# A change to a kernel

A Trainium2 kernel in Tile. Each change is traced through the code before it is run; then its result is given, and at the end why.

## The inputs

From the reference program:

~~~python
D_MODEL = 2048
BATCH = 1
SEQ = 256
DEPTH = 1
MEM_LEN = 256
MIX_W = D_MODEL
LRU_W = MIX_W // 4
LRU_BLOCKS = 4
LRU_CONV = 4
LRU_C = 8.0
ML_W = 3 * MIX_W // 8
ML_HEADS = 4
ML_DH = ML_W // ML_HEADS
ML_QKV_BLOCK = 4
ML_CONV = 4
ML_CHUNK = 128
MO_W = MIX_W - LRU_W - ML_W
MO_HEADS = 6
MO_DH = MO_W // MO_HEADS
MOBA_BLOCK = 256
MOBA_TOPK = 3
MOBA_Q_CHUNK = 16
XA_HEADS = 4
XA_DH = 128
XA_W = XA_HEADS * XA_DH
RMS_EPS = 1e-6
LN_EPS = 1e-5
NEG_INF = -1e30
SPLIT_SIZES = (LRU_W, LRU_W, ML_W, ML_W, ML_W, ML_HEADS, ML_HEADS, MO_W, MO_W, MO_W, MO_W)
IN_COLS = sum(SPLIT_SIZES)
SPLIT_POINTS = tuple(int(v) for v in np.cumsum(SPLIT_SIZES)[:-1])
kernel_name = "hybrid_lru_mlstm_moba_block"
~~~

The reference program's inputs, by name, type and shape:

~~~text
x: float32 [1, 256, 2048]
mem: float32 [1, 256, 2048]
mix_norm_g: float32 [1, 2048]
w_in: float32 [1, 2048, 6408]
lru_conv_w: float32 [1, 4, 512]
lru_conv_b: float32 [1, 512]
lru_wa: float32 [1, 4, 128, 128]
lru_ba: float32 [1, 512]
lru_wx: float32 [1, 4, 128, 128]
lru_bx: float32 [1, 512]
lru_lambda: float32 [1, 512]
ml_conv_w: float32 [1, 4, 768]
ml_conv_b: float32 [1, 768]
ml_wq: float32 [1, 192, 4, 4]
ml_wk: float32 [1, 192, 4, 4]
ml_wv: float32 [1, 192, 4, 4]
ml_bi: float32 [1, 4]
ml_bf: float32 [1, 4]
ml_norm_g: float32 [1, 768]
w_out: float32 [1, 2048, 2048]
xa_norm_g: float32 [1, 2048]
mem_norm_g: float32 [1, 2048]
xa_wq: float32 [1, 2048, 512]
xa_wkv: float32 [1, 2048, 1024]
xa_wo: float32 [1, 512, 2048]
final_norm_g: float32 [2048]
~~~

## The kernel

This version passes the check below. Parts that the changes do not touch are left out, as marked.

~~~python
from collections import deque
from contextlib import ExitStack
import concourse.bass as bass
import concourse.tile as tile
from concourse import mybir
from concourse._compat import with_exitstack
from concourse.masks import make_identity
F32 = mybir.dt.float32
F32R = mybir.dt.float32r
AF = mybir.ActivationFunctionType
OP = mybir.AluOpType
AX = mybir.AxisListType
PSUM = bass.MemoryType.PSUM
T = 256
D = 2048
NK = D // 128
ML_DH = 192
RMS_EPS = 1e-6
LN_EPS = 1e-5
SLOPES = [0.25, 0.0625, 0.015625, 0.00390625, 0.5, 0.125]
DH_SCALE = 128 ** -0.5
ML_SCALE = ML_DH ** -0.5
O_LX, O_LZ, O_U, O_O, O_Z, O_IF, O_Q, O_K, O_V, O_MZ = (
    0, 512, 1024, 1792, 2560, 3328, 3336, 4104, 4872, 5640)
def _cols(*starts):
    return [(s, 128) for s in starts]
def _t(off, *tiles):
    return [off + 128 * i for i in tiles]
GROUPS = [
# ... lines 30 to 61 left out
VEC = [("mix_g", 16), ("xa_g", 16), ("mem_g", 16), ("cw", 16), ("cb", 4), ("ba", 4), ("bx", 4),
       ("lam", 4), ("mcw", 24), ("mcb", 6), ("ng", 6), ("wq", 24), ("wk", 96), ("wv", 24), ("bif", 8)]
VO = {}
# ... lines 65 to 68 left out
NV = _n
def _chunks():
    out, off = [], 0
    for g, (name, mat, kind, act, cols) in enumerate(GROUPS):
        n = sum(c for _, c in cols)
        nk = 4 if mat == "xa_wo" else NK
        kc = 4 if n <= 256 else 2
        for j in range(nk // kc):
            out.append((g, j, kc, n, off))
            off += kc * 128 * n
    return out, off
CHUNKS, WS_SIZE = _chunks()
@with_exitstack
def kernel_body(ctx: ExitStack, tc: tile.TileContext, xT, memT, x, mem, ws, vec_d, lw_d, fg_d, out):
    nc = tc.nc
    V, S, P, G = nc.vector, nc.scalar, nc.tensor, nc.gpsimd
    cst = ctx.enter_context(tc.tile_pool(name="cst", bufs=1))
    acts = ctx.enter_context(tc.tile_pool(name="acts", bufs=8))
    wraw = ctx.enter_context(tc.tile_pool(name="wraw", bufs=4))
    whl = ctx.enter_context(tc.tile_pool(name="whl", bufs=6))
    wk = ctx.enter_context(tc.tile_pool(name="wk", bufs=1))
    bdp = ctx.enter_context(tc.tile_pool(name="bdp", bufs=2))
    sm = ctx.enter_context(tc.tile_pool(name="sm", bufs=1))
    selp = ctx.enter_context(tc.tile_pool(name="selp", bufs=1))
    accp = ctx.enter_context(tc.tile_pool(name="accp", bufs=4, space=PSUM))
    psp = ctx.enter_context(tc.tile_pool(name="psp", bufs=4, space=PSUM))
    ctx.enter_context(tc.manual_schedule())
    RAW_BUFS, SPLIT_AHEAD, WARM = 4, 4, 4
    nps = [0]
    def ps():
        nps[0] += 1
        return psp.tile([128, 512], F32, tag="ps", name=f"ps{nps[0]}")
    def big(tag, *shape):
        n = 1
        for s in shape:
            n *= s
        t = wk.tile([128, 1556], F32, tag=f"w{tag}", name=f"w{tag}")
        v = t[:, :n]
        if len(shape) == 2:
            v = v.rearrange("p (a b) -> p a b", a=shape[0])
        elif len(shape) == 3:
            v = v.rearrange("p (a b c) -> p a b c", a=shape[0], b=shape[1])
        return v
    def small(name, *shape):
        t = sm.tile([128, *shape], F32, name=name, tag=name)
        return t
    def tt(out, a, b, op):
        V.tensor_tensor(out, a, b, op)
    def stt(out, a, s, b, op0, op1):
        V.scalar_tensor_tensor(out, a, s, b, op0=op0, op1=op1)
    raw, hi_w, lo_w = {}, {}, {}
    vec = cst.tile([128, NV], F32, name="vec")
    def vc(name, i, n=1):
        return vec[:, VO[name] + i:VO[name] + i + n]
    def load(i, part=(0, 1)):
# ... lines 124 to 126 left out
        if i not in raw:
            raw[i] = wraw.tile([128, 1024], F32, tag="raw", name=f"raw{i}")
# ... lines 129 to 136 left out
    def split(i, part=(0, 1)):
# ... lines 138 to 143 left out
        else:
            h = whl.tile([128, 1024], F32R, tag="wh", name=f"wh{i}")
            l = whl.tile([128, 1024], F32R, tag="wl", name=f"wl{i}")
# ... lines 147 to 164 left out
    def act_pair(which, j):
        a = acts.tile([128, 2, 2, 256], F32R, tag="y" if which in "ym" else "x", name=f"a_{which}{j}")
        act_all[which][j] = a
        act_hi[which][j], act_lo[which][j] = a[:, :, 0, :], a[:, :, 1, :]
        return act_hi[which][j], act_lo[which][j]
    staged = {}
    def stage_load(which, src, j, part=(0, 2)):
        k0, k1 = part
        if j % 3 == 0 and k0 == 0:
            staged["big"] = big({"x": (5, 6, 7), "m": (5, 6, 9)}[which][j // 3], 3, 2, 256)
        t = staged["big"][:, j % 3]
        staged[which, j] = t
        nc.sync.dma_start(t[:, k0:k1], src[:, 2 * j + k0:2 * j + k1, :])
    def stage_split(which, gname, j, part=(0, 2)):
        t = staged[which, j]
        h, l = act_pair(which, j) if part[0] == 0 else (act_hi[which][j], act_lo[which][j])
        for kk in range(*part):
            gk = vc(gname, 2 * j + kk)
            if which == "x" and j < 1:
                V.tensor_scalar(h[:, kk, :], t[:, kk, :], gk, None, op0=OP.mult)
            else:
                S.activation(h[:, kk, :], t[:, kk, :], AF.Copy, scale=gk)
            stt(l[:, kk, :], t[:, kk, :], gk, h[:, kk, :].bitcast(F32), OP.mult, OP.subtract)
    def split_pair(which, j, src):
        h, l = act_pair(which, j)
        src = src.rearrange("p (a b) -> p a b", a=2)
        S.activation(h, src, AF.Copy)
        tt(l, src, h.bitcast(F32), OP.subtract)
    acc = {}
    def mm(i):
# ... lines 195 to 197 left out
        if j == 0:
            acc[g] = [accp.tile([128, 512], F32, tag="acc", name=f"acc_{name}{b}") for b in range(2)]
        a = acc[g]
        for kk in range(kc):
# ... lines 202 to 204 left out
            if kind == "C":
                both = act_all[act][k // 2][:, k % 2, :, :].rearrange("p a b -> p (a b)")
                for m in range(2):
                    sl = slice(kk * n + m * 128, kk * n + m * 128 + 128)
                    P.matmul(a[m], h[:, sl], both, start=first, stop=False, skip_group_check=True)
                    P.matmul(a[m][:, :256], l[:, sl], xh, start=False, stop=last, skip_group_check=True)
            elif kind == "W":
                mv_h, mv_l = xh, xl
                for m in range(n // 128):
                    o = a[m // 2][:, (m % 2) * 256:(m % 2) * 256 + 256]
                    sl = slice(kk * n + m * 128, kk * n + m * 128 + 128)
                    P.matmul(o, h[:, sl], mv_h, start=first and m % 2 == 0, stop=False, skip_group_check=True)
                    P.matmul(o, h[:, sl], mv_l, start=False, stop=False, skip_group_check=True)
                    if i:
                        P.matmul(o, l[:, sl], mv_h, start=False, stop=last, skip_group_check=True)
                for m in range(n // 128 if i == 0 else 0):
                    o = a[m // 2][:, (m % 2) * 256:(m % 2) * 256 + 256]
                    sl = slice(kk * n + m * 128, kk * n + m * 128 + 128)
                    P.matmul(o, l[:, sl], mv_h, start=False, stop=False, skip_group_check=True)
            else:
                mh, ml = h[:, kk * n:kk * n + n], l[:, kk * n:kk * n + n]
                for t in range(2):
                    if name == "cv" and j == 7:
                        continue
                    o = a[t][:, :n]
                    sl = slice(t * 128, t * 128 + 128)
                    P.matmul(o, xh[:, sl], mh, start=first, stop=False)
                    P.matmul(o, xh[:, sl], ml, start=False, stop=False)
                    P.matmul(o, xl[:, sl], mh, start=False, stop=last)
        if name == "cv" and j == 7:
            for t in range(2):
                for kk in range(2):
                    sl = slice(t * 128, t * 128 + 128)
                    xh, xl = act_hi[act][7][:, kk, sl], act_lo[act][7][:, kk, sl]
                    P.matmul(a[t], xh, h[:, kk * n:kk * n + n], start=False, stop=False)
                    P.matmul(a[t], xh, l[:, kk * n:kk * n + n], start=False, stop=False)
                    P.matmul(a[t], xl, h[:, kk * n:kk * n + n], start=False, stop=kk == 1)
    warm = small("warm", 2)
    V.memset(warm, 0.0)
    S.activation(warm, warm, AF.Copy)
    stage_load("x", xT, 0, (0, 1))
    nc.scalar.dma_start(vec[:, :16], vec_d[:, :16])
# ... lines 247 to 253 left out
    ones = cst.tile([128, 256], F32, name="ones")
    V.memset(ones, 1.0)
    p = ps()
    for _ in range(WARM):
        P.matmul(p[:, :256], ones[:, :128], ones, start=True, stop=True)
    ident = cst.tile([128, 128], F32, name="ident")
    make_identity(nc, ident)
    lw = big(9, 8, 128)
    def iota_dist(tile_ap, base):
        n = tile_ap.shape[-1]
        G.iota(tile_ap, pattern=[[-1, n]], base=base, channel_multiplier=1, allow_small_or_imprecise_dtypes=True)
        G.affine_select(tile_ap, tile_ap, pattern=[[-1, n]], compare_op=OP.is_ge, fill=1e32, base=base,
                        channel_multiplier=1)
    dmask = cst.tile([128, 32, 4], F32, name="dmask")
    bd = {}
    def expand(name, blk):
        t = bdp.tile([128, 6, 128], F32, name=f"bd_{name}", tag="bd")
        bd[name] = t
        for c in range(6):
            G.tensor_tensor(t[:, c, :].rearrange("p (b o) -> p b o", o=4), dmask,
                            blk(c)[:, None, :].to_broadcast([128, 32, 4]), OP.mult)
    def late_consts():
        G.memset(dmask, 1.0)
        G.affine_select(dmask, dmask, pattern=[[-4, 32], [0, 4]], compare_op=OP.is_ge, fill=0.0, base=0,
                        channel_multiplier=1)
        G.affine_select(dmask, dmask, pattern=[[4, 32], [0, 4]], compare_op=OP.is_ge, fill=0.0, base=3,
                        channel_multiplier=-1)
        qk, tmp = small("wqk", 6, 4), small("wqk_t", 6, 4)
        wq = vc("wq", 0, 24).rearrange("p (c o) -> p c o", o=4)
        wk_ = vc("wk", 0, 96).rearrange("p (c d o) -> p c d o", d=4, o=4)
        for o in range(4):
            dst = tmp if o else qk
            G.tensor_tensor(dst, wk_[:, :, :, o], wq[:, :, o:o + 1].to_broadcast([128, 6, 4]), OP.mult)
            if o:
                G.tensor_tensor(qk, qk, tmp, OP.add)
        expand("qk", lambda c: qk[:, c, :])
        expand("v", lambda c: vc("wv", 4 * c, 4))
    half = small("half", 8)
    V.memset(half, -0.5)
    def rstd_of(out_t, ssq, n, eps):
        V.tensor_scalar(out_t, ssq, 1.0 / n, eps, op0=OP.mult, op1=OP.add)
        w = out_t.shape[-1]
        G.tensor_tensor(out_t, out_t, half[:, :w], OP.pow)
    def log1p(out_t, e, name):
        n = e.shape[-1]
        s, q, s2 = small(name + "_s", n), small(name + "_q", n), small(name + "_s2", n)
        V.tensor_scalar(q, e, 2.0, None, op0=OP.add)
        V.reciprocal(q, q)
        tt(s, e, q, OP.mult)
        tt(s2, s, s, OP.mult)
        V.tensor_scalar(q, s2, 1.0 / 15.0, None, op0=OP.mult)
        for c in (13, 11, 9, 7, 5, 3):
            stt(q, q, 1.0 / c, s2, OP.add, OP.mult)
        stt(q, q, 1.0, s, OP.add, OP.mult)
        V.tensor_scalar(out_t, q, 2.0, None, op0=OP.mult)
    sp8, nsp8 = small("sp8", 4), small("nsp8", 4)
    def softplus_lam():
        lam = vc("lam", 0, 4)
        e, m = small("sp_e", 4), small("sp_m", 4)
        stt(e, lam, -1.0, lam, OP.mult, OP.max)
        S.activation(e, e, AF.Exp, scale=-1.0)
        log1p(sp8, e, "sp")
        V.tensor_scalar(m, lam, -1.0, 0.0, op0=OP.mult, op1=OP.max)
        tt(sp8, sp8, m, OP.add)
        V.tensor_scalar(sp8, sp8, 8.0, None, op0=OP.mult)
        V.tensor_scalar(nsp8, sp8, -1.0, None, op0=OP.mult)
    rstd = {}
    rrow = {}
    sq = {}
    def square(which, j):
        t = staged[which, j]
        if j == 0:
            sq[which] = small("mask", 512)
            S.activation(sq[which], t.rearrange("p a b -> p (a b)"), AF.Square)
        else:
            q = small("yt", 512)
            S.activation(q, t.rearrange("p a b -> p (a b)"), AF.Square)
            G.tensor_tensor(sq[which], sq[which], q, OP.add)
        if j == 7:
            G.tensor_tensor(sq[which][:, :256], sq[which][:, :256], sq[which][:, 256:], OP.add)
    ssqx = small("ssqx", 2, 2)
    xrow = {}
    def xrow_load(i):
        xrow[i] = big(i + 1, 1024)
        t, c = i // 2, i % 2 * 1024
        nc.sync.dma_start(xrow[i], x[t * 128:t * 128 + 128, c:c + 1024])
    def xrow_square(i):
        S.activation(xrow[i], xrow[i], AF.Square, accum_out=ssqx[:, i // 2, i % 2:i % 2 + 1])
    def stats(which):
        r = small(f"rstd_{which}", 2)
        rstd[which] = r
        if which == "x":
            V.reduce_sum(r, ssqx, axis=AX.X)
            rstd_of(r, r, D, RMS_EPS)
        else:
            p = ps()
            for t in range(2):
                P.matmul(p[:, t:t + 1], sq[which][:, t * 128:t * 128 + 128], ones[:, 0:1], start=True, stop=True)
            rstd_of(r, p[:, 0:2], D, RMS_EPS)
        d = small("yt", 512)[:, :256].rearrange("p (a b) -> p a b", a=2)
        for t in range(2):
            V.tensor_scalar(d[:, t, :], ident, r[:, t:t + 1], None, op0=OP.mult)
        yield
        p = ps()
        P.matmul(p[:, :256], ones[:, :128], d.rearrange("p a b -> p (a b)"), start=True, stop=True)
        rr = small("rrow", 256)
        rrow[which] = rr
        S.activation(rr, p[:, :256], AF.Copy)
    def rb(which):
        return rrow[which][:, None, :].to_broadcast([128, 2, 256])
    def bank(a, b):
        return a[b].rearrange("p (a b) -> p a b", a=2)
    def fold(dst, a, which=None):
        e = small("ev", 2, 256)
        for m in range(2):
            S.activation(e[:, m, :], a[m][:, 256:], AF.Copy)
            tt(e[:, m, :] if which else dst[:, m, :], a[m][:, :256], e[:, m, :], OP.add)
        if which:
            G.tensor_tensor(dst, e, rb(which), OP.mult)
    L = {}
    def lru_evac(a):
        xp = big(1, 4, 259)
        L["xp"] = xp
        V.memset(xp[:, :, 0:3], 0.0)
        for b in range(2):
            tt(xp[:, 2 * b:2 * b + 2, 3:259], bank(a, b), rb("x"), OP.mult)
        yield
    def lru_core():
        xp = L["xp"]
        xc = big(2, 4, 256)
        for c in range(4):
            S.activation(xc[:, c, :], xp[:, c, 0:256], AF.Identity, scale=vc("cw", 4 * c), bias=vc("cb", c))
            for j in range(1, 4):
                stt(xc[:, c, :], xp[:, c, j:j + 256], vc("cw", 4 * c + j), xc[:, c, :], OP.mult, OP.add)
            yield
        r, ig = big(3, 4, 256), big(4, 4, 256)
        for c in range(4):
            p = ps()
            P.matmul(p[:, :256], lw[:, c, :], xc[:, c, :], start=True, stop=True)
            P.matmul(p[:, 256:], lw[:, 4 + c, :], xc[:, c, :], start=True, stop=True)
            S.activation(r[:, c, :], p[:, :256], AF.Sigmoid, bias=vc("ba", c))
            S.activation(ig[:, c, :], p[:, 256:], AF.Sigmoid, bias=vc("bx", c))
            if c % 2:
                yield
        aa, th = big(5, 4, 256), big(6, 4, 256)
        for c in range(4):
            S.activation(aa[:, c, :], r[:, c, :], AF.Exp, scale=nsp8[:, c:c + 1])
            S.activation(th[:, c, :], r[:, c, :], AF.Tanh, scale=sp8[:, c:c + 1])
            if c % 2:
                yield
        tt(r, aa, aa, OP.mult)
        yield
        stt(th, r, 1.0, th, OP.add, OP.mult)
        yield
        S.activation(th, th, AF.Sqrt)
        tt(ig, ig, xc, OP.mult)
        yield
        tt(ig, th, ig, OP.mult)
        yield
        for c in range(4):
            V.tensor_tensor_scan(r[:, c, :], aa[:, c, :], ig[:, c, :], 0.0, op0=OP.mult, op1=OP.add)
        L["h"] = r
        yield
    def lru_z(a, c):
        if c == 0:
            L["sz"] = big(1, 4, 256)
        dst = L["sz"][:, c:c + 2, :]
        fold(dst, a, "x")
        yield HARD
        S.activation(dst, dst, AF.Silu)
        yield
    def lru_y():
        for j in range(2):
            yt = small("yt", 512)
            tt(yt, L["h"][:, 2 * j:2 * j + 2, :].rearrange("p a b -> p (a b)"),
               L["sz"][:, 2 * j:2 * j + 2, :].rearrange("p a b -> p (a b)"), OP.mult)
            split_pair("y", j, yt)
            yield
    M = {}
    def u_evac(a, c):
        if c == 0:
            M["u"] = big(7, 6, 259)
            V.memset(M["u"][:, :, 0:3], 0.0)
        if c < 4:
            tt(M["u"][:, c:c + 2, 3:259], bank(a, c // 2), rb("x"), OP.mult)
        else:
            fold(M["u"][:, c:c + 2, 3:259], a, "x")
        yield
    def ml_conv():
        u, uc = M["u"], big(8, 6, 256)
        M["uc"] = uc
        for c in range(6):
            S.activation(uc[:, c, :], u[:, c, 0:256], AF.Identity, scale=vc("mcw", 4 * c), bias=vc("mcb", c))
            for j in range(1, 4):
                stt(uc[:, c, :], u[:, c, j:j + 256], vc("mcw", 4 * c + j), uc[:, c, :], OP.mult, OP.add)
            yield
        for c in range(0, 6, 2):
            S.activation(uc[:, c:c + 2, :], uc[:, c:c + 2, :], AF.Silu)
        yield HARD
        yield HARD
    def o_evac(a, part):
        if part == 0:
            M["o"] = big(9, 2, 768)
            M["if"] = small("if", 2, 8)
            for t in range(2):
                stt(M["if"][:, t, :], a[t][:, 384:392], rstd["x"][:, t:t + 1], vc("bif", 0, 8), OP.mult, OP.add)
        for t in range(2):
            S.activation(M["o"][:, t, part * 384:part * 384 + 384], a[t][:, :384], AF.Sigmoid,
                         scale=rstd["x"][:, t:t + 1])
        yield
    def ml_gates():
# ... lines 465 to 468 left out
        lf3 = lf.rearrange("p (a b) -> p a b", a=2)
        stt(e3, f, -1.0, f, OP.mult, OP.max)
        S.activation(e, e, AF.Exp, scale=-1.0)
        log1p(lf, e, "lf")
        stt(lf3, f, 0.0, lf3, OP.min, OP.subtract)
        cmask = small("mask", 512)[:, :384]
        M["mask"] = cmask
        G.memset(cmask, 0.0)
        for sl, n in ((slice(0, 256), 256), (slice(256, 384), 128)):
            G.affine_select(cmask[:, sl], cmask[:, sl], pattern=[[1, n]], compare_op=OP.is_ge, fill=-1e30, base=0,
                            channel_multiplier=-1)
        w = big(6, 4, 256)[:4]
        sel = selp.tile([128, 4, 128], F32R, name="sel")
        ones_r = ones[:, :128]
        M["sel"] = sel
        for h in range(4):
            G.affine_select(sel[:, h, :], ones_r, pattern=[[0, 128]], compare_op=OP.is_equal, fill=0.0,
                            base=-h, channel_multiplier=1)
        nrow = [selp.tile([128, 256], F32R, name=f"nrow{i}") for i in range(2)]
        for r in nrow:
            G.memset(r.bitcast(F32), 0.0)
        M["nrow"] = nrow
        yield HARD
        yield HARD
        p = ps()
        for t in range(2):
            P.transpose(p[:4, t * 128:t * 128 + 128], lf3[:, t, :], ident)
            P.transpose(p[:4, 256 + t * 128:256 + t * 128 + 128], iff[:, t, 0:4], ident)
        cb, av, cm, ncm = (w[:, i, :] for i in range(4))
        V.tensor_tensor_scan(cb, ones[:4, :], p[:4, 0:256], 0.0, op0=OP.mult, op1=OP.add)
        tt(av, p[:4, 256:512], cb, OP.subtract)
        V.tensor_tensor_scan(cm, ones[:4, :], av, 0.0, op0=OP.mult, op1=OP.max)
        V.tensor_scalar(ncm, cm, -1.0, None, op0=OP.mult)
        tt(cb, ncm, cb, OP.subtract)
        nh, nl = (r[:4, :] for r in M["nrow"])
        V.tensor_copy(nh, ncm)
        tt(nl, ncm, nh.bitcast(F32), OP.subtract)
        yield HARD
        p = ps()
        for t in range(2):
            P.transpose(p[:, t * 8:t * 8 + 4], av[:, t * 128:t * 128 + 128], ident[:4, :4])
            P.transpose(p[:, t * 8 + 4:t * 8 + 8], cb[:, t * 128:t * 128 + 128], ident[:4, :4])
        p3 = p[:, :16].rearrange("p (a b) -> p a b", a=2)
        acol, enb = small("acol", 2, 4), small("enb", 2, 4)
        V.tensor_copy(acol, p3[:, :, 0:4])
        S.activation(enb, p3[:, :, 4:8], AF.Exp)
        M["acol"], M["enb"] = acol, enb
        yield HARD
    def ml_qkv():
        u, uc = M["u"], M["uc"]
        qT, v = big(2, 4, 256), big(4, 2, 4, 193)
        M["q"], M["v"] = qT, v
        qh = selp.tile([128, 4, 256], F32, name="qh")
        M["qh"] = qh
        for i in range(4):
            G.memset(qh[64 - 64 * (i % 2):128 - 64 * (i % 2), i, :], 0.0)
        V.memset(v[:, :, :, 192:193], 1.0)
        for c in range(0, 6, 2):
            p = ps()
            for cc in range(2):
                P.matmul(p[:, cc * 256:cc * 256 + 256], bd["qk"][:, c + cc, :], uc[:, c + cc, :], start=True, stop=True)
            for cc in range(2):
                pc = p[:, cc * 256:cc * 256 + 256]
                if c + cc in (1, 4):
                    for i in range(2):
                        r = slice(64 * i, 64 * i + 64)
                        S.activation(M["qh"][r, (c + cc) // 3 * 2 + i, :], pc[r], AF.Copy, scale=ML_SCALE)
                else:
                    S.activation(qT[:, FULL.index(c + cc), :], pc, AF.Copy, scale=ML_SCALE)
            yield
        for t in range(2):
            for hp in range(2):
                p = ps()
                for c in range(3):
                    P.matmul(p[:, c * 128:c * 128 + 128], u[:, 3 * hp + c, 3 + t * 128:3 + t * 128 + 128],
                             bd["v"][:, 3 * hp + c, :], start=True, stop=True)
                S.activation(v[:, t, 2 * hp:2 * hp + 2, 0:192], p[:, :384].rearrange("p (a b) -> p a b", a=2), AF.Copy)
            yield
    FULL = [0, 2, 3, 5]
    HALF = [1, 1, 4, 4]
    def ml_heads():
        qT, qh, kT, v = M["q"], M["qh"], M["uc"], M["v"]
        acol, cmask = M["acol"], M["mask"]
        hh = big(3, 2, 768)
        M["h"] = hh
        E, Sp, PT, ND = {}, {}, {}, {}
        def scores(h):
            pn = ps()
            for i in range(2):
                P.matmul(pn[:, :256], M["sel"][:, h, :], M["nrow"][i], start=i == 0, stop=i == 1)
            e = small(f"mo_l{h % 3}", 384)
            E[h] = e
            stt(e[:, :256], pn[:, :256], acol[:, 0, h:h + 1], cmask[:, :256], OP.add, OP.add)
            stt(e[:, 256:], pn[:, 128:256], acol[:, 1, h:h + 1], cmask[:, 256:], OP.add, OP.add)
            S.activation(e, e, AF.Exp)
            p = ps()
            f, hf = FULL[h], HALF[h]
            for sl, s0, j0 in ((slice(0, 256), 0, 0), (slice(256, 384), 128, 128)):
                P.matmul(p[:, sl], kT[:, f, s0:s0 + 128], qT[:, h, j0:256], start=True, stop=False)
                P.matmul(p[:, sl], kT[:, hf, s0:s0 + 128], qh[:, h, j0:256], start=False, stop=True)
            tt(e, p[:, :384], e, OP.mult)
        def values(h):
            e = E[h]
            for t in range(2):
                if h % 2 == 0:
                    ND[t] = ps()
                o = ND[t][:, (h % 2) * 193:(h % 2) * 193 + 193]
                P.matmul(o, e[:, t * 128:t * 128 + 128], v[:, 0, h, :], start=True, stop=t == 0)
                if t:
                    P.matmul(o, e[:, 256:384], v[:, 1, h, :], start=False, stop=True)
        def outputs(hp):
            for t in range(2):
                nd = ND[t][:, :386].rearrange("p (a b) -> p a b", a=2)
                rd = small("ml_rd", 2)
                tt(rd, nd[:, :, 192], M["enb"][:, t, 2 * hp:2 * hp + 2], OP.max)
                stt(rd, nd[:, :, 192], -1.0, rd, OP.mult, OP.max)
                V.reciprocal(rd, rd)
                for hh_ in range(2):
                    h = 2 * hp + hh_
                    sl = slice(h * 192, h * 192 + 192)
                    stt(hh[:, t, sl], nd[:, hh_, 0:192], rd[:, hh_:hh_ + 1], M["o"][:, t, sl], OP.mult, OP.mult)
        for n in range(6):
            if n < 4:
# ... lines 592 to 599 left out
    def ml_norm():
        hh = M["h"]
        mv, rs = small("ml_mv", 8, 2), small("ml_rs", 8)
        for t in range(2):
# ... lines 604 to 607 left out
            yield
        V.tensor_scalar(rs, mv[:, :, 1], LN_EPS, None, op0=OP.add)
        G.tensor_tensor(rs, rs, half[:, :8], OP.pow)
        yield
        for t in range(2):
            for h in range(4):
                sl = slice(h * 192, h * 192 + 192)
                i = 4 * t + h
                V.tensor_scalar(hh[:, t, sl], hh[:, t, sl], mv[:, i, 0:1], rs[:, i:i + 1], op0=OP.subtract, op1=OP.mult)
            yield
    def gate_z(group, a):
        if group == "z0":
            M["sz"] = big(6, 2, 768)
            parts = [(0, 512, M["sz"], 0)]
        elif group == "z1":
            B["sz"] = big(2, 2, 768)
            parts = [(0, 256, M["sz"], 512), (256, 512, B["sz"], 0)]
        else:
            parts = [(0, 512, B["sz"], 256)]
        for t in range(2):
            for c0, c1, dst, d0 in parts:
                S.activation(dst[:, t, d0:d0 + c1 - c0], a[t][:, c0:c1], AF.Silu, scale=rstd["x"][:, t:t + 1])
        yield
    def to_channels(src, c):
        p = ps()
        for cc in range(2):
            for t in range(2):
                P.transpose(p[:, cc * 256 + t * 128:cc * 256 + t * 128 + 128],
                            src[:, t, (c + cc) * 128:(c + cc) * 128 + 128], ident)
        return p
    def ml_y():
        hh, sz = M["h"], M["sz"]
        for t in range(2):
            tt(hh[:, t, :], hh[:, t, :], sz[:, t, :], OP.mult)
        yield
        for j in range(3):
            p = to_channels(hh, 2 * j)
            h, l = act_pair("y", 2 + j)
            for cc in range(2):
                sl = slice(cc * 256, cc * 256 + 256)
                ng = vc("ng", 2 * j + cc)
                S.activation(h[:, cc, :], p[:, sl], AF.Copy, scale=ng)
                stt(l[:, cc, :], p[:, sl], ng, h[:, cc, :].bitcast(F32), OP.mult, OP.subtract)
            yield
    B = {}
    def qk_evac(which, tag, a, c):
        if c == 0:
            B[which] = big(tag, 6, 256)
        fold(B[which][:, c:c + 2, :], a, "x")
        yield
    def v_evac(a, part):
        if part == 0:
            B["v"] = big(9, 2, 768)
        for t in range(2):
            S.activation(B["v"][:, t, part * 384:part * 384 + 384], a[t][:, :384], AF.Copy, scale=rstd["x"][:, t:t + 1])
        yield
    def mo_heads():
# ... lines 665 to 667 left out
        iota_dist(dist[:, 128:], 128)
        o = big(1, 2, 768)
        B["o"] = o
        Lg, PT, RS = {}, {}, {}
        def scores(h):
            p = ps()
            P.matmul(p[:, 0:128], q[:, h, 0:128], k[:, h, 0:128], start=True, stop=True)
            P.matmul(p[:, 128:384], q[:, h, 128:256], k[:, h, :], start=True, stop=True)
            l = small(f"mo_l{h % 3}", 384)
            Lg[h] = l
            stt(l, dist, -SLOPES[h] / DH_SCALE, p[:, :384], OP.mult, OP.add)
            mx, sm_ = small(f"mo_mx{h % 3}", 2), small(f"mo_sm{h}", 2)
            V.reduce_max(mx[:, 0:1], l[:, 0:128], axis=AX.X)
            V.reduce_max(mx[:, 1:2], l[:, 128:384], axis=AX.X)
            V.tensor_scalar(mx, mx, -DH_SCALE, None, op0=OP.mult)
            for t, sl in ((0, slice(0, 128)), (1, slice(128, 384))):
                S.activation(l[:, sl], l[:, sl], AF.Exp, scale=DH_SCALE, bias=mx[:, t:t + 1], accum_out=sm_[:, t:t + 1])
            V.reciprocal(sm_, sm_)
            RS[h] = sm_
        def transposes(h):
            l = Lg[h]
            p = ps()
            for i in range(3):
                P.transpose(p[:, i * 128:i * 128 + 128], l[:, i * 128:i * 128 + 128], ident)
            pt = small(f"mo_p{h % 3}", 384)
            PT[h] = pt
            S.activation(pt, p[:, :384], AF.Copy)
        def values(h):
            pt = PT[h]
            p = ps()
            vs = slice(h * 128, h * 128 + 128)
            P.matmul(p[:, 0:128], pt[:, 0:128], v[:, 0, vs], start=True, stop=True)
            P.matmul(p[:, 128:256], pt[:, 128:256], v[:, 0, vs], start=True, stop=False)
            P.matmul(p[:, 128:256], pt[:, 256:384], v[:, 1, vs], start=False, stop=True)
            for t in range(2):
                S.activation(o[:, t, vs], p[:, t * 128:t * 128 + 128], AF.Copy, scale=RS[h][:, t:t + 1])
        for n in range(10):
            if n >= 4:
# ... lines 706 to 711 left out
    def mo_y(j0, j1):
        o, sl = B["o"], slice(256 * j0, 256 * j1)
        for t in range(2):
            tt(o[:, t, sl], o[:, t, sl], B["sz"][:, t, sl], OP.mult)
        yield
        for j in range(j0, j1):
            split_pair("y", 5 + j, to_channels(o, 2 * j))
            yield
    X1 = {}
    XT_TAGS = (3, 4, 7, 8)
    ssq1 = small("ssq1", 2, 4)
    def x1_load(g):
        X1[g] = big(XT_TAGS[g], 2, 512)
        nc.sync.dma_start(X1[g], bass.AP(tensor=x.tensor, offset=x.offset + g * 512,
                                         ap=[[D, 128], [128 * D, 2], [1, 512]]))
        yield
    def x1_evac(a, g):
        t1 = X1[g]
        for t in range(2):
            tt(t1[:, t, :], a[t], t1[:, t, :], OP.add)
            junk = small("yt", 512)
            S.activation(junk, t1[:, t, :], AF.Square, accum_out=ssq1[:, t, g:g + 1])
        yield
        for j in range(2):
            p = ps()
            for kk in range(2):
                for t in range(2):
                    P.transpose(p[:, kk * 256 + t * 128:kk * 256 + t * 128 + 128],
                                t1[:, t, (2 * j + kk) * 128:(2 * j + kk) * 128 + 128], ident)
            split_pair("h", 2 * g + j, p)
            yield
    def x1_rstd():
        r = small("rstd_1", 2)
        rstd["1"] = r
        V.reduce_sum(r, ssq1, axis=AX.X)
        rstd_of(r, r, D, RMS_EPS)
        yield
    C = {}
    def ck_evac(a, c):
        if c == 0:
            C["k"] = big(1, 4, 256)
        fold(C["k"][:, c:c + 2, :], a, "m")
        yield
    def cq_evac(a, c):
        if c == 0:
            C["q"] = big(2, 4, 256)
        qT = C["q"]
        fold(qT[:, c:c + 2, :], a)
        if c == 0:
            yield
            return
        sc, nsc = small("ca_sc", 2), small("ca_nsc", 2)
        V.tensor_scalar(sc, rstd["1"], DH_SCALE, None, op0=OP.mult)
        V.tensor_scalar(nsc, rstd["1"], -DH_SCALE, None, op0=OP.mult)
        yield
        pr = [big(6, 4, 256), big(9, 4, 256)]
        for t in range(2):
            mx, sm_ = small(f"ca_mx{t}", 4), small(f"ca_sm{t}", 4)
            for hp in range(2):
                p = ps()
                for hh_ in range(2):
                    h = 2 * hp + hh_
                    P.matmul(p[:, hh_ * 256:hh_ * 256 + 256], qT[:, h, t * 128:t * 128 + 128], C["k"][:, h, :],
                             start=True, stop=True)
                V.reduce_max(mx[:, 2 * hp:2 * hp + 2], p.rearrange("p (a b) -> p a b", a=2), axis=AX.X)
                V.tensor_scalar(mx[:, 2 * hp:2 * hp + 2], mx[:, 2 * hp:2 * hp + 2], nsc[:, t:t + 1], None, op0=OP.mult)
                for hh_ in range(2):
                    h = 2 * hp + hh_
                    S.activation(pr[t][:, h, :], p[:, hh_ * 256:hh_ * 256 + 256], AF.Exp, scale=sc[:, t:t + 1],
                                 bias=mx[:, h:h + 1], accum_out=sm_[:, h:h + 1])
            V.reciprocal(sm_, sm_)
            for h in range(4):
                V.tensor_scalar(pr[t][:, h, :], pr[t][:, h, :], sm_[:, h:h + 1], None, op0=OP.mult)
            yield
        C["pT"] = [big(2, 4, 2, 128), big(5, 4, 2, 128)]
        for t in range(2):
            for hp in range(2):
                p = ps()
                for i in range(4):
                    h, m = 2 * hp + i // 2, i % 2
                    P.transpose(p[:, i * 128:i * 128 + 128], pr[t][:, h, m * 128:m * 128 + 128], ident)
                S.activation(C["pT"][t][:, 2 * hp:2 * hp + 2, :, :].rearrange("p a b c -> p (a b c)"), p, AF.Copy)
            yield
    def c_pair(t):
        a = acts.tile([128, 2, 2, 256], F32R, tag="x", name=f"a_c{t}")
        return a[:, 0, :, :], a[:, 1, :, :]
    def cv_out(a):
        v = [wk.tile([128, 512], F32, tag=f"w{i}", name=f"cv{i}") for i in (6, 1)]
        S.activation(v[0], a[0], AF.Copy, scale=rstd["m"][:, 0:1])
        V.tensor_scalar(v[1], a[1], rstd["m"][:, 1:2], None, op0=OP.mult)
        C["oh"], C["ol"] = [], []
        pv = [ps(), ps()]
        for t in range(2):
            for h in range(4):
                P.matmul(pv[t][:, h * 128:h * 128 + 128], v[0][:, h * 128:h * 128 + 128], C["pT"][t][:, h, 0, :],
                         start=h == 0, stop=False, skip_group_check=True)
        for t in range(2):
            p = pv[t]
            for h in range(4):
                P.matmul(p[:, h * 128:h * 128 + 128], v[1][:, h * 128:h * 128 + 128], C["pT"][t][:, h, 1, :],
                         start=False, stop=True, skip_group_check=True)
            oh, ol = (v.rearrange("p a b -> p (a b)") for v in c_pair(t))
            S.activation(oh, p, AF.Copy)
            tt(ol, p, oh.bitcast(F32), OP.subtract)
            C["oh"].append(oh)
            C["ol"].append(ol)
    ssq2 = small("ssq2", 2, 5)
    fgt = []
    XG = {}
    def fg_load(tags):
        for i, tag in enumerate(tags):
            t = big(tag, 1024)
            fgt.append(t)
            nc.sync.dma_start(t, bass.AP(tensor=fg_d.tensor, offset=fg_d.offset + i * 1024, ap=[[0, 128], [1, 1024]]))
    def wo_unit(first, g, t, parts=1):
        w = 512 // parts
        xg = acts.tile([128, 2, 2, 256], F32, tag="y", name=f"xg{g}{t}")
        xg = xg.rearrange("p a b c -> p (a b c)")[:, :512]
        XG[g, t] = xg
        for c in range(parts):
            p = ps()[:, :w]
            for h in range(4):
                i = first + 2 * g + h // 2
                hw, lw_ = hi_w[i], lo_w[i]
                sl, n = slice(h * 128, h * 128 + 128), (h % 2) * 512 + c * w
                P.matmul(p, C["oh"][t][:, sl], hw[:, n:n + w], start=h == 0, stop=False)
                P.matmul(p, C["oh"][t][:, sl], lw_[:, n:n + w], start=False, stop=False)
                P.matmul(p, C["ol"][t][:, sl], hw[:, n:n + w], start=False, stop=h == 3)
            cs = slice(c * w, c * w + w)
            x1 = X1[g][:, t, cs]
            tt(x1, p, x1, OP.add)
            S.activation(p, x1, AF.Square, accum_out=ssq2[:, t, g + c:g + c + 1])
            if g == 3 and c == parts - 1:
                part = small(f"rstd_2{t}", 1)
                V.reduce_sum(part, ssq2[:, t, 0:g + c], axis=AX.X)
                V.tensor_scalar(part, part, 1.0 / D, RMS_EPS, op0=OP.mult, op1=OP.add)
                rstd[f"2{t}"] = part
            gc = (g % 2) * 512 + c * w
            tt(xg[:, cs], x1, fgt[g // 2][:, gc:gc + w], OP.mult)
    def final(t):
        r = rstd[f"2{t}"]
        stt(r, ssq2[:, t, 3 + t:4 + t], 1.0 / D, r, OP.mult, OP.add)
        G.tensor_tensor(r, r, half[:, :1], OP.pow)
        for g in range(4):
            x1 = XG[g, t]
            if g % 2:
                S.activation(x1, x1, AF.Copy, scale=r)
                nc.sync.dma_start(out[t * 128:t * 128 + 128, g * 512:g * 512 + 512], x1)
            else:
                V.tensor_scalar(x1, x1, r, None, op0=OP.mult)
                nc.sync.dma_start(out[t * 128:t * 128 + 128, g * 512:g * 512 + 512], x1)
    queue = deque()
    def bg(*gens):
        queue.extend(gens)
    def urgent(*gens):
        for g in reversed(gens):
            queue.appendleft(g)
    HARD = True
    def step(n=1):
        while queue and n > 0:
            try:
                if next(queue[0]):
                    return
                n -= 1
            except StopIteration:
                queue.popleft()
    def drain():
        while queue:
            step()
    def idle(n):
        for _ in range(n):
            yield
    def mem_stats():
        for j in range(10):
            if j < 8:
                stage_load("m", memT, j)
            if j >= 2:
                square("m", j - 2)
            yield
        yield from idle(2)
        yield from stats("m")
    def call(f, *args):
        f(*args)
        return
        yield
    def done(name, a):
# ... lines 898 to 940 left out
        elif name.startswith("cq"):
            urgent(cq_evac(a, int(name[2])))
        elif name == "cv":
            C["acc"] = a
    first_wo = next(i for i, c in enumerate(CHUNKS) if GROUPS[c[0]][0] == "wo0")
    NS = first_wo
# ... lines 947 to 955 left out
    for i in range(NS):
        while nsx < 8 and nsx <= i + 2:
            stage_split("x", "mix_g", nsx)
            nsx += 1
# ... lines 960 to 999 left out
def kernel(**inputs):
# ... lines 1001 to 1005 left out
    def tok_t(m):
        return np.ascontiguousarray(m.T.reshape(NK, 128, T).transpose(1, 0, 2))
# ... lines 1008 to 1015 left out
    def col(v):
        return v.reshape(-1, 128).T
    def taps(w):
        return w.T.reshape(-1, 128, 4).transpose(1, 0, 2).reshape(128, -1)
    def blocks(w):
        return w.reshape(6, 128, 4).transpose(1, 0, 2).reshape(128, 24)
    vec = np.concatenate([
# ... lines 1023 to 1028 left out
        np.tile(np.concatenate([a["ml_bi"][0], a["ml_bf"][0]])[None, :], (128, 1))], axis=1)
# ... lines 1030 to 1034 left out
    aps = [nc.dram_tensor(k, v.shape, F32, kind="ExternalInput").ap() for k, v in arrays.items()]
    out = nc.dram_tensor("out", (T, D), F32, kind="ExternalOutput").ap()
# ... lines 1037 to 1041 left out
~~~

## The check

Each version is built for the chip and then run in the instruction-level simulator with its race detector on. The run must end, and the outputs must be finite and agree with the reference within bounds. A version can fail by a data race, a semaphore race, a deadlock, NaN or inf, wrong values, a read of memory that it has not written, or a refusal by the build. The simulator fills memory that was never written with NaN and refuses most reads of bytes that still belong to an earlier tile. Tile gives a tile its slot at its first write; tiles of one tag take their slots in the order in which the code first writes them, while other ready work may be reordered; a deadlock over slots is found when the kernel is built. The race detector takes semaphore waits and drains, with what follows from them, as order. Queue order serves between TensorE's matmuls and transposes, except in the row-tile case below; on another engine it does not order a compute instruction's write after an earlier compute instruction's read, whatever the distance. It also counts as data races, when nothing orders them, two engines on one PSUM bank and 32-partition quadrant, reads included; two matmuls from different row tiles of one tiling mode into one bank and quadrant; and two Pool instructions in which different Q7 cores both read or both write the same 16 partitions, the cores being counted from each operand's start partition. A wait on an engine's compute instruction covers its earlier compute instructions. Most reads of SBUF or PSUM bytes last written under another tensor's name are refused, padding included.

## Change 1, to the kernel above

~~~diff
--- before.py
+++ after.py
@@ -370,6 +370,11 @@
             tt(e[:, m, :] if which else dst[:, m, :], a[m][:, :256], e[:, m, :], OP.add)
         if which:
             G.tensor_tensor(dst, e, rb(which), OP.mult)
+    def halves(h, l, a, which=None):
+        e = small("ev", 2, 256)
+        fold(e, a, which)
+        S.activation(h, e, AF.Copy)
+        tt(l, e, h.bitcast(F32), OP.subtract)
     L = {}
     def lru_evac(a):
         xp = big(1, 4, 259)
@@ -518,7 +523,7 @@
         u, uc = M["u"], M["uc"]
         qT, v = big(2, 4, 256), big(4, 2, 4, 193)
         M["q"], M["v"] = qT, v
-        qh = selp.tile([128, 4, 256], F32, name="qh")
+        qh = selp.tile([128, 4, 256], F32, tag="qh", name="qh")
         M["qh"] = qh
         for i in range(4):
             G.memset(qh[64 - 64 * (i % 2):128 - 64 * (i % 2), i, :], 0.0)
@@ -749,14 +754,15 @@
     C = {}
     def ck_evac(a, c):
         if c == 0:
-            C["k"] = big(1, 4, 256)
-        fold(C["k"][:, c:c + 2, :], a, "m")
+            C["kl"], C["kh"] = big(1, 4, 256).bitcast(F32R), big(5, 4, 256).bitcast(F32R)
+        halves(C["kh"][:, c:c + 2, :], C["kl"][:, c:c + 2, :], a, "m")
         yield
     def cq_evac(a, c):
         if c == 0:
-            C["q"] = big(2, 4, 256)
-        qT = C["q"]
-        fold(qT[:, c:c + 2, :], a)
+            C["ql"] = big(2, 4, 256).bitcast(F32R)
+            C["qh"] = selp.tile([128, 4, 256], F32R, tag="qh", name="cqh")
+        qh, ql, kh, kl = C["qh"], C["ql"], C["kh"], C["kl"]
+        halves(qh[:, c:c + 2, :], ql[:, c:c + 2, :], a)
         if c == 0:
             yield
             return
@@ -771,8 +777,10 @@
                 p = ps()
                 for hh_ in range(2):
                     h = 2 * hp + hh_
-                    P.matmul(p[:, hh_ * 256:hh_ * 256 + 256], qT[:, h, t * 128:t * 128 + 128], C["k"][:, h, :],
-                             start=True, stop=True)
+                    o, sl = p[:, hh_ * 256:hh_ * 256 + 256], slice(t * 128, t * 128 + 128)
+                    P.matmul(o, qh[:, h, sl], kh[:, h, :], start=hh_ == 0, stop=False, skip_group_check=True)
+                    P.matmul(o, qh[:, h, sl], kl[:, h, :], start=False, stop=False, skip_group_check=True)
+                    P.matmul(o, ql[:, h, sl], kh[:, h, :], start=False, stop=True, skip_group_check=True)
                 V.reduce_max(mx[:, 2 * hp:2 * hp + 2], p.rearrange("p (a b) -> p a b", a=2), axis=AX.X)
                 V.tensor_scalar(mx[:, 2 * hp:2 * hp + 2], mx[:, 2 * hp:2 * hp + 2], nsc[:, t:t + 1], None, op0=OP.mult)
                 for hh_ in range(2):
@@ -783,38 +791,52 @@
             for h in range(4):
                 V.tensor_scalar(pr[t][:, h, :], pr[t][:, h, :], sm_[:, h:h + 1], None, op0=OP.mult)
             yield
-        C["pT"] = [big(2, 4, 2, 128), big(5, 4, 2, 128)]
+        ph = C["ph"] = [big(2, 4, 256).bitcast(F32R), big(5, 4, 256).bitcast(F32R)]
+        pl = C["pl"] = [big(1, 4, 256).bitcast(F32R), selp.tile([128, 4, 256], F32R, tag="qh", name="pl1")]
         for t in range(2):
             for hp in range(2):
                 p = ps()
                 for i in range(4):
                     h, m = 2 * hp + i // 2, i % 2
                     P.transpose(p[:, i * 128:i * 128 + 128], pr[t][:, h, m * 128:m * 128 + 128], ident)
-                S.activation(C["pT"][t][:, 2 * hp:2 * hp + 2, :, :].rearrange("p a b c -> p (a b c)"), p, AF.Copy)
+                p = p.rearrange("p (a b c) -> p a b c", a=2, b=2)
+                for m in range(2):
+                    h = ph[m][:, 2 * hp:2 * hp + 2, t * 128:t * 128 + 128]
+                    S.activation(h, p[:, :, m, :], AF.Copy)
+                    tt(pl[m][:, 2 * hp:2 * hp + 2, t * 128:t * 128 + 128], p[:, :, m, :], h.bitcast(F32), OP.subtract)
             yield
     def c_pair(t):
         a = acts.tile([128, 2, 2, 256], F32R, tag="x", name=f"a_c{t}")
         return a[:, 0, :, :], a[:, 1, :, :]
     def cv_out(a):
-        v = [wk.tile([128, 512], F32, tag=f"w{i}", name=f"cv{i}") for i in (6, 1)]
-        S.activation(v[0], a[0], AF.Copy, scale=rstd["m"][:, 0:1])
-        V.tensor_scalar(v[1], a[1], rstd["m"][:, 1:2], None, op0=OP.mult)
+        vh, vl = [], []
+        for m in range(2):
+            v = big((6, 9)[m], 2, 512).bitcast(F32R)
+            r = rstd["m"][:, m:m + 1]
+            S.activation(v[:, 0, :], a[m], AF.Copy, scale=r)
+            stt(v[:, 1, :], a[m], r, v[:, 0, :].bitcast(F32), OP.mult, OP.subtract)
+            vh.append(v[:, 0, :])
+            vl.append(v[:, 1, :])
         C["oh"], C["ol"] = [], []
         pv = [ps(), ps()]
-        for t in range(2):
-            for h in range(4):
-                P.matmul(pv[t][:, h * 128:h * 128 + 128], v[0][:, h * 128:h * 128 + 128], C["pT"][t][:, h, 0, :],
-                         start=h == 0, stop=False, skip_group_check=True)
-        for t in range(2):
-            p = pv[t]
-            for h in range(4):
-                P.matmul(p[:, h * 128:h * 128 + 128], v[1][:, h * 128:h * 128 + 128], C["pT"][t][:, h, 1, :],
-                         start=False, stop=True, skip_group_check=True)
-            oh, ol = (v.rearrange("p a b -> p (a b)") for v in c_pair(t))
-            S.activation(oh, p, AF.Copy)
-            tt(ol, p, oh.bitcast(F32), OP.subtract)
+        def part(h, m):
+            o, vs = pv[h // 2][:, h % 2 * 256:h % 2 * 256 + 256], slice(h * 128, h * 128 + 128)
+            P.matmul(o, vh[m][:, vs], C["ph"][m][:, h, :], start=m == 0 and h % 2 == 0, stop=False, skip_group_check=True)
+            P.matmul(o, vh[m][:, vs], C["pl"][m][:, h, :], start=False, stop=False, skip_group_check=True)
+            P.matmul(o, vl[m][:, vs], C["ph"][m][:, h, :], start=False, stop=m == 1, skip_group_check=True)
+        def outs(hp):
+            oh, ol = c_pair(hp)
+            src = pv[hp].rearrange("p (a b) -> p a b", a=2)
+            S.activation(oh, src, AF.Copy)
+            tt(ol, src, oh.bitcast(F32), OP.subtract)
             C["oh"].append(oh)
             C["ol"].append(ol)
+        for h, m in ((0, 0), (1, 0), (2, 0), (0, 1), (1, 1)):
+            part(h, m)
+        outs(0)
+        for h, m in ((3, 0), (2, 1), (3, 1)):
+            part(h, m)
+        outs(1)
     ssq2 = small("ssq2", 2, 5)
     fgt = []
     XG = {}
@@ -833,10 +855,11 @@
             for h in range(4):
                 i = first + 2 * g + h // 2
                 hw, lw_ = hi_w[i], lo_w[i]
-                sl, n = slice(h * 128, h * 128 + 128), (h % 2) * 512 + c * w
-                P.matmul(p, C["oh"][t][:, sl], hw[:, n:n + w], start=h == 0, stop=False)
-                P.matmul(p, C["oh"][t][:, sl], lw_[:, n:n + w], start=False, stop=False)
-                P.matmul(p, C["ol"][t][:, sl], hw[:, n:n + w], start=False, stop=h == 3)
+                n, sl = (h % 2) * 512 + c * w, slice(t * 128, t * 128 + 128)
+                oh, ol = C["oh"][h // 2][:, h % 2, sl], C["ol"][h // 2][:, h % 2, sl]
+                P.matmul(p, oh, hw[:, n:n + w], start=h == 0, stop=False)
+                P.matmul(p, oh, lw_[:, n:n + w], start=False, stop=False)
+                P.matmul(p, ol, hw[:, n:n + w], start=False, stop=h == 3)
             cs = slice(c * w, c * w + w)
             x1 = X1[g][:, t, cs]
             tt(x1, p, x1, OP.add)
~~~

### Trace

1. The diff, hunk by hunk.
   - New helper `halves(h, l, a, which)`: takes `small("ev", 2, 256)`, calls `fold(e, a, which)`, then writes an F32R high part on ScalarE and a low part on VectorE.
   - `ml_qkv`: `qh` gets the explicit tag `"qh"` in `selp` (bufs=1, 4096 bytes per partition).
   - `ck_evac`: `C["k"]` in w1 becomes `C["kl"]` in w1 and `C["kh"]` in w5, through `halves`.
   - `cq_evac`: `C["q"]` in w2 becomes `C["ql"]` in w2 and `C["qh"]` in the `selp` tag `"qh"`, through `halves`.
   - Scores: three F32R matmuls per head into one `ps` bank, with `start` only on the first head.
   - `C["pT"]` becomes `ph` (w2, w5) and `pl` (w1, `selp` `"qh"`), indexed by memory half m.
   - `cv_out`: v goes to w6 and w9 as high and low; `pv` is now per head pair instead of per token half.
   - `wo_unit`: indexes `oh`, `ol` by head pair and token slice.

2. `selp` tag. Question: can the three tiles of tag `"qh"` share one slot? M's `qh` is last read by `P.matmul(p[:, sl], kT[:, hf, ...], qh[:, h, j0:256], ...)` in the heads stage. `cqh` is first written in `cq_evac` with c=0, after the mixer. `pl1` is first written by the `tt(pl[m]...)` after the transposes, and `cqh` is last read by the score matmuls, which precede the softmax that the transposes read. The three lifetimes do not overlap, and all are 4 x 256 x 4 = 4096 bytes. Closed by that order.

3. Score matmuls. For hp=0, hh_=0, `start=True` writes columns 0-255 and clears the bank's bits. For hh_=1, `start=False` meets clear bits on columns 256-511 and overwrites; the next two matmuls add. This is the idiom that the Trainium skill's PSUM page allows for two groups with disjoint columns in one bank: only the first issued matmul has `first_mm`. Both heads write all 128 partitions. The numbers come out as qh·kh + qh·kl + ql·kh.

4. Transposed probabilities. In `p`, block i holds head 2hp + i//2 and half m = i%2, so the view `(a b c)` with a=2, b=2 gives a=head, b=m, c=128 tokens. `p[:, :, m, :]` is [128, 2, 128], and it goes to `ph[m][:, 2hp:2hp+2, t*128:...]`, also [128, 2, 128]. The shapes match. w2 held `ql`, w5 `kh` and w1 `kl`; all are last read by the scores for t=1, hp=1, which come earlier. Each `tt` has only one PSUM input. Closed.

5. `cv_out`. `part` order is (0,0), (1,0), (2,0), (0,1), (1,1), then `outs(0)`, then (3,0), (2,1), (3,1). Bank pv[0]: head 0, m=0 starts; head 1, m=0 overwrites columns 256-511 with clear bits; m=1 adds to both. Bank pv[1]: (2,0) starts, (3,0) overwrites its own columns, then both accumulate. `outs(0)` reads a complete pv[0]; the PE work that follows is in pv[1], another bank. `wo_unit` then takes `C["oh"][h // 2][:, h % 2, sl]`, a [128, 128] stationary operand for token half t, which agrees with the layout. Tag w9 is free of `pr[1]` after the transposes. The `fg_load` call with its tags is in left-out lines, so an overlap with w9 cannot be settled here.

6. `halves` and tag `"ev"`. Each `small(name, ...)` runs `t = sm.tile([128, *shape], F32, name=name, tag=name)`, and `sm` has `bufs=1`. Every call therefore makes a new tile on one slot per tag. `halves` executes `e = small("ev", 2, 256)`; call this tile E1, not yet written. It then calls `fold(e, a, which)`, whose first line is `e = small("ev", 2, 256)` again: tile E2, same tag, same single slot. Question: are both alive at once?

7. First call, `ck_evac(a, 0)` with `which="m"`, run by hand. m=0: `S.activation(e[:, 0, :], a[0][:, 256:], AF.Copy)` writes E2, so E2 takes the only `"ev"` slot. `tt(e[:, 0, :], a[0][:, :256], e[:, 0, :], OP.add)` stays inside E2. m=1 does the same with `a[1]`. Then `G.tensor_tensor(dst, e, rb(which), OP.mult)` has dst = E1 and e = E2. This is the first write of E1, so E1 needs the `"ev"` slot here. E2 gives that slot up only after its last reader, and its last reader is this same instruction. The instruction waits for the slot that only its own completion frees.

8. Could the older callers show that this pattern is harmless? They pass a dst elsewhere: `L["sz"][:, c:c + 2, :]`, `M["u"]` or `B[which]`, all in `wk` tags. There E2 is the only live `"ev"` tile, and each next call waits for the previous one's last reader, which has no dependence on the next. The new caller is the first whose dst has tag `"ev"`.

9. Could the slot order go the other way, with E1 first? A slot is given at the first write, not at the `tile()` call, so E1 holds nothing while E2 is filled. Had E1 taken the slot first, it would still be needed by `S.activation(h, e, AF.Copy)` after E2's writes, and the cycle would remain. Nor do E1 and E2 alias: a second `tile()` call yields a separate tile.

10. Second caller, `cq_evac` with `which=None`: `S.activation(e[:, 0, :], ...)` writes E2, then `tt(dst[:, 0, :], a[0][:, :256], e[:, 0, :], OP.add)` writes E1 while reading E2. E2 is also needed for m=1. The same self-wait, one instruction earlier.

11. Is the path reached? The dispatch of `ck` in `done` is left out, but `C["kh"]` has no other writer and the printed `cq` branch calls `cq_evac`, which reads `C["kh"]`; that branch alone meets step 10. No data-dependent condition guards either.

12. Weighing. The PSUM groups, layouts and `selp` reuse hold on the printed lines; w9 against `fg_load` is open. The `"ev"` cycle does not depend on schedule or data: two live tiles are asked of one slot inside one instruction. A slot deadlock is found at build, before any value could be wrong, so the forecast is a deadlock.

Verdict before the run: it deadlocks (chance of passing: 3 in 100).

### Result

The version deadlocked.

~~~text
DeadlockException: Deadlock detected!
Tile ev_4098 (needed by I-4104, InstTensorTensor from kernel.py::372) is waiting for a slot of tag 'ev' (without tag= or offset=, a tile's tag is its name) of pool 'sm' (bufs=1); all of that tag's slots are held by ev_4099.
Tile raw152_4117 (needed by I-4118, InstDMACopy from kernel.py::135) is waiting for a slot of tag 'raw' of pool 'wraw' (bufs=4); all of that tag's slots are held by raw148_3986, raw149_4018, raw150_4048, raw151_4078.
If the tiles on a line above must be live at the same time, raise bufs= for their tag or give some of them another tag.
  line 1060, in kernel: with tile.TileContext(nc) as tc:
~~~

## Trying a fix

Step 7 found it: `ev_4098` is E1, first written by I-4104, `fold`'s `G.tensor_tensor`; `ev_4099` is E2, holding the only slot. `halves` needs storage outside `"ev"`, which also cures step 10. The `"yt"` slot already has the size. The `raw152_4117` line is likely a backlog.

~~~diff
--- before.py
+++ after.py
@@ -372,5 +372,5 @@
             G.tensor_tensor(dst, e, rb(which), OP.mult)
     def halves(h, l, a, which=None):
-        e = small("ev", 2, 256)
+        e = small("yt", 2, 256)
         fold(e, a, which)
         S.activation(h, e, AF.Copy)
~~~

E1 takes the `"yt"` slot and E2 the `"ev"` slot, so both can live. `"yt"` already holds 512 floats, so no space is added. `halves` has no yield, and `rb("m")` needs `stats("m")` to have finished with its own `"yt"` tile. The open risk is a second deadlock that the first hid: `fg_load` has its tags on left-out lines and may hold w9 or w5. Still, passing is likely. Chance of passing: 80 in 100.

The patched version passed the check.

The run confirms that a slot outside `"ev"` for the tile of `halves` cures the fault; it was not run on a chip. The three-part matmuls stay. What it gives up is some freedom: `halves` now shares the `"yt"` slot with `junk` in `x1_evac`, so it may wait for `junk`. The forecast's doubt about `fg_load` was a guess at left-out lines, and this pass shows no such deadlock. No other printed place needs mending.

## Why change 1 failed

The rule comes from the check's text: a tile gets its slot at its first write, so with `bufs=1` an instruction cannot make the first write of one tile while it reads another of the same tag. Before the change, the printed callers of `fold` gave a `dst` in `wk`, under another tag, so the tile inside `fold` had the `"ev"` slot to itself.

On a chip. The build stops while the instructions are being ordered, so no program exists and nothing reaches a chip.

The trace in hindsight. Steps 6 and 7 decided it, and the message reports the multiply that step 7 names.

Step 10 is false in "one instruction earlier". With `which` set, the blocked write is the fifth instruction of `fold` (two activations, two adds, then the multiply); without it, the add of m=0 is the second, so three earlier. The failing run did not test that block, as the build stopped on the multiply.

Step 11 inferred the `ck` path past the left-out dispatch in `done`. The message settles that it is reached, since `ck_evac` is the one caller that gives `halves` a `which`. Step 5 left w9 against `fg_load` open, and step 12 carried that doubt forward; the patched version keeps those lines and passed, which settles it for this check.

To carry over. When a new helper passes a scratch tile as the destination of an existing helper, check whether both helpers take tiles of the same tag, and whether that tag has fewer slots than the tiles that must be live at once. One instruction that reads the inner tile while it first writes the outer needs both live, which `bufs=1` cannot give.
